# A change to a kernel

A Trainium2 kernel in Tile. Each change is traced through the code before it is run; then its result is given, and at the end why.

## The inputs

From the reference program:

~~~python
D_MODEL = 1024
BATCH = 1
SEQ = 512
DEPTH = 1
GRID_W = 64
CTX_LEN = 256
HEAD_DIM = 64
ATTN_HEADS = 8
ATTN_KV_HEADS = 2
GQA_GROUP = ATTN_HEADS // ATTN_KV_HEADS
RET_HEADS = 8
ATTN_WIDTH = ATTN_HEADS * HEAD_DIM
KV_WIDTH = ATTN_KV_HEADS * HEAD_DIM
RET_WIDTH = RET_HEADS * HEAD_DIM
MIX_WIDTH = ATTN_WIDTH + RET_WIDTH
IN_PROJ_WIDTH = ATTN_WIDTH + 2 * KV_WIDTH + 4 * RET_WIDTH
SPLITS = (ATTN_WIDTH, ATTN_WIDTH + KV_WIDTH, ATTN_WIDTH + 2 * KV_WIDTH,
          ATTN_WIDTH + 2 * KV_WIDTH + RET_WIDTH, ATTN_WIDTH + 2 * KV_WIDTH + 2 * RET_WIDTH,
          ATTN_WIDTH + 2 * KV_WIDTH + 3 * RET_WIDTH)
FFN_HIDDEN = -(-8 * D_MODEL // (3 * 256)) * 256
N_MOD = 6
QBLOCK = 128
RET_CHUNK = 128
ROPE_BASE = 10000.0
ATTN_SCALE = HEAD_DIM ** -0.5
EPS = 1e-6
N_MIXERS = 2
N_HY_LAYERS = (DEPTH + N_MIXERS - 1) // N_MIXERS
N_ML_LAYERS = DEPTH // N_MIXERS
SHORT_W = 3
HY_EMB_BANDS = 16
HY_EMB_DIM = 1 + 2 * HY_EMB_BANDS
HY_FILTER_WIDTH = 64
ML_HEADS = 4
def setup_inputs(seed=0):
    out = dict(first_inputs(seed))
    for name, value in second_inputs(seed + 1).items():
        if name != "x":
            out[name + "_2"] = value
    return out
def setup_inputs(seed=0):
    import zlib
    import numpy as np
    out = dict(_drawn_inputs(seed))
    spreads = {}
    factors = {'g_post_mix': 3.685,
     'g_pre_ffn': 2.929,
     'g_post_ffn': 3.753,
     'q_norm_g': 8.0,
     'k_norm_g': 8.0,
     'mod_b_2': 3.708,
     'norm_g_2': 8.0,
     'final_g_2': 19.845,
     'hy_b_in_2': 8.0,
     'hy_sc_b_2': 8.0,
     'hy_f_b1_2': 8.0,
     'hy_f_b2_2': 8.0,
     'hy_f_b3_2': 7.363,
     'hy_freq_2': 8.0,
     'hy_b_out_2': 200.0,
     'ffn_conv_b_2': 58.98}
    for name, (base, spread) in spreads.items():
        noise = np.random.default_rng([zlib.crc32(name.encode()), seed]).standard_normal(out[name].shape)
        drawn = base * np.exp(spread * noise) if base else spread * noise
        out[name] = jnp.asarray(drawn.astype(out[name].dtype))
    for name, factor in factors.items():
        out[name] = (out[name] * factor).astype(out[name].dtype)
    return out
~~~

## The kernel

This version passes the check below. Parts that the changes do not touch are left out, as marked.

~~~python
import math
from contextlib import ExitStack
import numpy as np
import concourse.bass as bass
from concourse import mybir
from concourse.masks import make_identity
F32 = mybir.dt.float32
F32R = mybir.dt.float32r
AF = mybir.ActivationFunctionType
ALU = mybir.AluOpType
AX = mybir.AxisListType
PSUM = bass.MemoryType.PSUM
DRAM = bass.MemoryType.DRAM
D = 1024
N = 512
NCTX = 256
KD = 8
FH = 2816
EPS = 1e-6
C1 = 6.28125
C2 = 2.0 * math.pi - C1
MAGIC = 12582912.0
PI_LO = 3.1415925
NT4 = 28
NT2 = 12
PARTS1 = ((0, 6), (6, 11))
PARTS2 = ((0, 6), (6, 11))
def build(ctx, tc, d):
    nc = tc.nc
    V, A, G, PE = nc.vector, nc.scalar, nc.gpsimd, nc.tensor
    uid = [0]
    def nm(s):
        uid[0] += 1
        return f"{s}_{uid[0]}"
    const = ctx.enter_context(tc.tile_pool(name="const", bufs=1))
    tmp = ctx.enter_context(tc.tile_pool(name="tmp", bufs=2))
    dram = ctx.enter_context(tc.tile_pool(name="dram", bufs=1, space=DRAM))
    psp = ctx.enter_context(tc.tile_pool(name="psp", bufs=2, space=PSUM))
    def t4(shape, dt=F32):
        return tmp.tile(shape, dt, tag="t4", name=nm("t4"), bufs=NT4)
    def t2(shape, dt=F32):
        return tmp.tile(shape, dt, tag="t2", name=nm("t2"), bufs=NT2)
    def sm(shape, dt=F32):
        return tmp.tile(shape, dt, tag="sm", name=nm("sm"), bufs=12)
    def pa2():
        return psp.tile([128, 2, 512], F32, tag="pa", name=nm("pa"), bufs=2)
    def pb():
        return psp.tile([128, 512], F32, tag="pb", name=nm("pb"), bufs=3)
    def pg():
        return psp.tile([128, 512], F32, tag="pg", name=nm("pg"), bufs=1)
    def f(ap):
        return ap.bitcast(F32)
    def split(hi, lo, src):
        A.activation(hi, src, AF.Copy)
        V.tensor_tensor(lo, src, f(hi), op=ALU.subtract)
    def wload(view, shape, own=True):
        raw = tmp.tile(shape, F32, tag="raw", name=nm("raw"), bufs=4)
        nc.sync.dma_start(out=raw, in_=view)
        if own:
            hi = tmp.tile(shape, F32R, tag="hi", name=nm("hi"), bufs=4)
            lo = tmp.tile(shape, F32R, tag="lo", name=nm("lo"), bufs=4)
        else:
            hi, lo = t4(shape, F32R), t4(shape, F32R)
        split(hi, lo, raw)
        return hi, lo
    def mm3(ps, pairs, start=True, stop=True):
        ops = ([(a, c) for a, b, c, e in pairs] + [(a, e) for a, b, c, e in pairs]
               + [(b, c) for a, b, c, e in pairs])
        for i, (l, r) in enumerate(ops):
            PE.matmul(ps, l, r, start=start and i == 0, stop=stop and i == len(ops) - 1)
    def bcl(a, n):
        return a.rearrange("p (m o) -> p m o", o=1).to_broadcast([a.shape[0], a.shape[1], n])
    def hchunks(n):
        his, los = [], []
        for _ in range(n):
            a = t4([128, 2, 512], F32R)
            his.append(a[:, 0])
            los.append(a[:, 1])
        return his, los
    ident = const.tile([128, 128], F32, name="ident")
    make_identity(nc, ident)
    mhalf = const.tile([128, 8], F32, name="mhalf")
    G.memset(mhalf, -0.5)
    def rstd(out, ms):
        G.tensor_scalar(out, ms, 1.0, EPS, op0=ALU.mult, op1=ALU.add)
        G.tensor_tensor(out, out, mhalf[:, :out.shape[-1]], op=ALU.pow)
    tabs = {}
    def load_tabs(i0, i1):
        raws = {}
        for i in range(i0, i1):
            raws[i] = t2([128, 4, 128])
            nc.sync.dma_start(out=raws[i], in_=d["k_tab"][:, 4 * i:4 * i + 4])
        return raws
    def split_tabs(raws):
        for i, raw in raws.items():
            hl = t4([128, 2, 4, 128], F32R)
            split(hl[:, 0], hl[:, 1], raw)
            tabs[i] = hl
    def tb(i):
        return tabs[i // 4][:, 0, i % 4], tabs[i // 4][:, 1, i % 4]
    def load_tok(src, eng=None):
        t = t4([128, 1024])
        (eng or nc.sync).dma_start(out=t, in_=src)
        return t
    vrows = t2([128, 4, 128])
    nc.sync.dma_start(out=vrows, in_=d["p_rows"].rearrange("(b p) e -> p b e", p=128))
    cols = const.tile([128, 512], F32, name="cols")
    pcol = pb()
    for b in range(4):
        PE.transpose(pcol[:, 128 * b:128 * b + 128], vrows[:, b], ident)
    V.tensor_copy(cols, pcol)
    def col(key, i=0, w=1):
        return cols[:, _ROWS[key] + i:_ROWS[key] + i + w]
    fpar = t4([128, 708])
    for h in range(2):
        nc.sync.dma_start(out=fpar[64 * h:64 * h + 64], in_=d["p_filter"])
    sel12 = const.tile([12, 12, 32], F32, name="sel12")
    V.tensor_copy(sel12, ident[:12, :12].rearrange("p (a o) -> p a o", o=1).to_broadcast([12, 12, 32]))
    selr = const.tile([128, 4, 128], F32, name="selr")
    V.tensor_copy(selr, ident[:, 0:128:32].rearrange("p (a o) -> p a o", o=1).to_broadcast([128, 4, 128]))
    cm = const.tile([128, 2, 8, 32], F32, name="cm")
    V.memset(cm, 0.0)
    csl = const.tile([128, 24], F32, name="csl")
    A.activation(csl, cols[:, 0:24], AF.Silu)
    V.tensor_copy(cm[:, 0, :, 0], csl[:, 0:8])
    V.tensor_copy(cm[:, 0, :, 1], csl[:, 8:16])
    V.tensor_copy(cm[:, 1, :, 0], csl[:, 16:24])
    modc = const.tile([128, 2, 48], F32, name="modc")
    modcc = const.tile([128, 16], F32, name="modcc")
    mrow = {}
    def mod_round(blk, r):
        w = d["w_mod"] if blk == 0 else d["mod_w_2"]
        br = t2([12, 512])
        nc.sync.dma_start(out=br, in_=d["b_mod"] if blk == 0 else d["mod_b_2"])
        ps = pg()
        for k in range(8):
            raws = []
            for h in range(2):
                if blk + r == 0 and k >= 6:
                    raw = t4([128, 1024])
                else:
                    tag = ("raw", "hi", "lo")[k % 3] if blk + r == 0 else "raw"
                    raw = tmp.tile([128, 1024], F32, tag=tag, name=nm("raw"), bufs=4)
                nc.sync.dma_start(out=raw, in_=w[128 * k:128 * k + 128, 2048 * r + 1024 * h:2048 * r + 1024 * h + 1024])
                raws.append(raw)
            for g in range(4):
                PE.matmul(ps[32 * g:32 * g + 32], cm[:, blk, k], raws[g // 2][:, 512 * (g % 2):512 * (g % 2) + 512],
                          start=k == 0, stop=False, tile_position=(0, 32 * g))
            yield
        for g in range(4):
            PE.matmul(ps[32 * g:32 * g + 32], sel12[:, 4 * r + g], br, start=False, stop=True,
                      tile_position=(0, 32 * g))
        ms = tmp.tile([128, 512], F32, tag="ms", name=nm("ms"), bufs=4)
        V.tensor_copy(ms, ps)
        pt = pg()
        for q in range(4):
            PE.transpose(pt[:, 128 * q:128 * q + 128], ms[:, 128 * q:128 * q + 128], ident)
        src = pt.rearrange("p (q g e) -> p g q e", q=4, g=4)
        V.tensor_copy(modc[:, blk, 16 * r:16 * r + 16].rearrange("p (g q) -> p g q", g=4), src[:, :, :, 0])
        if blk == 0 and r == 0:
            V.tensor_copy(modcc.rearrange("p (g q) -> p g q", g=4), src[:, :, :, 1])
        mrow[blk, r] = ms
        yield
    def make_gate(blk, r, g0, gpost):
        dst = t4([128, 1024])
        for h in range(2):
            pg = pb()
            PE.matmul(pg, selr[:, g0 + h], mrow[blk, r], start=True, stop=True)
            o = slice(512 * h, 512 * h + 512)
            if gpost is None:
                A.activation(dst[:, o], pg, AF.Copy)
            else:
                V.tensor_tensor(dst[:, o], pg, gpost[:, o], op=ALU.mult)
        return dst
    scol = const.tile([128, 5, 8], F32, name="scol")
    def make_scale(i, sc, gk, g0=0):
        V.scalar_tensor_tensor(scol[:, i], sc, 1.0, col(gk, g0, 8), op0=ALU.add, op1=ALU.mult)
    wor = []
    def load_wor(ch2):
        t = t4([128, 2, 512])
        for h in range(2):
            src = d["hy_f_wout_2"].rearrange("k (w n) -> k w n", w=2)[:, :, 512 * ch2:512 * ch2 + 512]
            nc.sync.dma_start(out=t[64 * h:64 * h + 64], in_=src)
        wor.append(t)
    first = mod_round(0, 0)
    next(first)
    load_wor(0)
    negt = const.tile([128, 4], F32, name="negt")
    nc.sync.dma_start(out=negt, in_=d["k_negt"])
    delta = t4([128, 1024])
    nc.sync.dma_start(out=delta, in_=d["k_delta"].partition_broadcast(128))
    next(first)
    raws = load_tabs(0, 3)
    for _ in range(6):
        next(first)
    tok_in = {}
    for name, n in (("ctx", 2), ("x", 4)):
        for t in range(n):
            tok_in[name, t] = load_tok(d[name][128 * t:128 * t + 128])
    load_wor(1)
    fbt = fpar[:, 192:196]
    hcur = None
    for l in range(3):
        ps = pb()[:, 0:256]
        for h in range(2):
            p = slice(64 * h, 64 * h + 64)
            if l == 0:
                q = slice(64 * h, 64 * h + 33)
                PE.matmul(ps[p], fpar[q, 0:64], fpar[q, 196 + 256 * h:452 + 256 * h], start=True, stop=True,
                          tile_position=(64 * h, 64 * h))
            else:
                PE.matmul(ps[p], fpar[p, 64 * l:64 * l + 64], hcur[p], start=True, stop=True,
                          tile_position=(64 * h, 64 * h))
# ... lines 214 to 216 left out
        V.tensor_scalar(kq, u, 1.0 / (2.0 * math.pi), MAGIC, op0=ALU.mult, op1=ALU.add)
        V.tensor_scalar(kq, kq, MAGIC, None, op0=ALU.subtract)
        for cst in (C1, C2):
            V.scalar_tensor_tensor(u, kq, -cst, u, op0=ALU.mult, op1=ALU.add)
# ... lines 221 to 231 left out
    kspec = dram.tile([128, 4, 4, 2, 256], F32, name="kspec")
    ones = const.tile([128, 32], F32, name="ones")
    V.memset(ones, 1.0)
    FC = [0, 1, 2, 3]
    FCN = {2: 4, 3: 5}
    FS = [6, 7, 8, 9]
    FSN = {2: 10, 3: 11}
    def fwd_terms(part, name):
        base, neg = (FC, FCN) if part == 0 else (FS, FSN)
        r0 = 0 if name[0] == "P" else 1
        r1 = r0 + 2
        return [(base[r0], r0), (neg[r1] if name[1:] else base[r1], r1)]
    sinv = const.tile([128, 8], F32, name="sinv")
    f_ab, f_in = {}, {}
    def filter_in(q):
        wo = t4([128, 2, 2, 256], F32R)
        split(wo[:, 0], wo[:, 1], wor[q // 2][:, :, 256 * (q % 2):256 * (q % 2) + 256])
        win_ = t4([128, 4, 256])
        for r in range(4):
            A.activation(win_[:, r], delta[:, 256 * q:256 * q + 256], AF.Exp, scale=negt[:, r:r + 1])
        f_in[q] = wo, win_
# ... lines 253 to 262 left out
                            win_[:, r:r + 1].to_broadcast([128, 2, 256]), op=ALU.mult)
            if r == 0:
                V.memset(hv[0:1, 1], 0.0)
            hvs.append(hv)
        for r in range(4):
            sa = t2([128, 2, 256])
            for i, op in enumerate((ALU.add, ALU.subtract)):
                G.tensor_tensor(sa[:, i], hvs[r][:, 0], hvs[r][:, 1], op=op)
            sas.append(sa)
        for r in range(4):
            hl = t4([128, 2, 2, 256], F32R)
            split(hl[:, 0], hl[:, 1], sas[r])
            ab.append(hl)
        for r in range(4):
            av_ = t2([128, 512])
            A.activation(av_, hvs[r].rearrange("p w e -> p (w e)"), AF.Abs)
            avs.append(av_)
        ps = pb()
        for c in range(2):
            for n in range(8):
                PE.matmul(ps[:, 32 * c:32 * c + 32], avs[n // 2][:, 256 * (n % 2) + 128 * c:256 * (n % 2) + 128 * c + 128],
                          ones, start=n == 0, stop=n == 7)
        V.reciprocal(sinv[:, 2 * q:2 * q + 2], ps[:, 0:64:32])
        f_ab[q] = ab
    def filter_dft(q):
        ab = f_ab.pop(q)
        kb = [t4([128, 2, 2, 256]) for _ in range(2)]
        def tr(ps, part, tpart, name):
            mm3(ps, [(tb(ti)[0], tb(ti)[1], ab[r][:, 0, part], ab[r][:, 1, part]) for ti, r in fwd_terms(tpart, name)])
        for i, (pn_, qn_) in enumerate((("P", "Q"), ("P'", "Q'"))):
            ps = pa2()
            for part in range(2):
                o = slice(256 * part, 256 * part + 256)
                tr(ps[:, 0, o], part, part, pn_)
                tr(ps[:, 1, o], part, part if i == 0 else 1 - part, qn_)
            qs_ = t2([128, 512])
            if i == 0:
                A.activation(qs_, ps[:, 1], AF.Copy)
            else:
                A.activation(qs_[:, 0:256], ps[:, 1, 0:256], AF.Copy)
                A.activation(qs_[:, 256:512], ps[:, 1, 256:512], AF.Copy, scale=-1.0)
            for n, op in enumerate((ALU.add, ALU.subtract)):
                V.tensor_tensor(kb[n][:, i].rearrange("p a e -> p (a e)"), ps[:, 0], qs_, op=op)
        for n in range(2):
            nc.sync.dma_start(out=kspec[:, q, 2 * n:2 * n + 2], in_=kb[n])
    for _ in first:
        pass
    make_scale(0, modc[:, 0, 8:16], "g_pre_mix")
    make_scale(1, modcc[:, 8:16], "g_pre_mix")
    def fillers1():
        yield from mod_round(0, 1)
        yield from mod_round(0, 2)
        make_scale(2, modc[:, 0, 32:40], "g_pre_ffn")
    def fillers2():
        for r in range(3):
            yield from mod_round(1, r)
        make_scale(3, modc[:, 1, 8:16], "norm_g", 0)
        make_scale(4, modc[:, 1, 32:40], "norm_g", 8)
    filler = [fillers1(), fillers2()]
    def fill(i, n=1):
        for _ in range(n):
            next(filler[i], None)
    class NormT:
        def __init__(self, scale, bias, hi, lo):
            self.scale, self.bias, self.hi, self.lo, self.xh = scale, bias, hi, lo, {}
        def tile(self, t, src, keep=True):
            ss = sm([128, 2])
            xn = t4([128, 1024]) if keep else src
            junk = tmp.tile([128, 1024], F32, tag="junk", name=nm("junk"), bufs=1)
            A.activation(junk, src, AF.Square, scale=1.0 / 32, accum_out=ss[:, 0:1])
            rstd(ss[:, 1:2], ss[:, 0:1])
            V.tensor_scalar(xn, src, ss[:, 1:2], None, op0=ALU.mult)
            self.xh[t] = xn
        def pair(self, t):
            scale, bias = self.scale, self.bias
            o = slice(128 * (t - 1), 128 * (t - 1) + 256)
            for c0 in range(0, 8, 2):
                ps = pb()
                for c in range(c0, c0 + 2):
                    for u in range(2):
                        p0 = 256 * (c - c0) + 128 * u
                        PE.transpose(ps[:, p0:p0 + 128], self.xh[t - 1 + u][:, 128 * c:128 * c + 128], ident)
                hf = t2([128, 512])
                for c in range(c0, c0 + 2):
                    pc = ps[:, 256 * (c - c0):256 * (c - c0) + 256]
                    hc = hf[:, 256 * (c - c0):256 * (c - c0) + 256]
                    A.activation(self.hi[c][:, o], pc, AF.Identity, bias=bias[:, c:c + 1], scale=scale[:, c:c + 1])
                    V.tensor_scalar(hc, pc, scale[:, c:c + 1], bias[:, c:c + 1], op0=ALU.mult, op1=ALU.add)
                    eng = G if c0 % 4 == 2 else V
                    eng.tensor_tensor(self.lo[c][:, o], hc, f(self.hi[c][:, o]), op=ALU.subtract)
    c_hi, c_lo = [], []
    for _ in range(4):
        t = t4([128, 2, 2, 256], F32R)
        c_hi += [t[:, 0, i] for i in range(2)]
        c_lo += [t[:, 1, i] for i in range(2)]
    split_tabs(raws)
    filter_in(0)
    for q in range(5):
        if q < 3:
            filter_in(q + 1)
        if q < 4:
            filter_taps(q)
        if q > 0:
            filter_dft(q - 1)
    ntc = NormT(scol[:, 1], modcc[:, 0:8], c_hi, c_lo)
    for t in range(2):
        ntc.tile(t, tok_in["ctx", t], keep=False)
    h_hi, h_lo = hchunks(8)
    nt = NormT(scol[:, 0], modc[:, 0, 0:8], h_hi, h_lo)
    for t in range(4):
        nt.tile(t, tok_in["x", t], keep=False)
# ... lines 374 to 378 left out
    pbc = const.tile([128, 144], F32, name="pbc")
# ... lines 380 to 386 left out
    rpos = const.tile([128, 4], F32, name="rpos")
    nc.sync.dma_start(out=rpos, in_=d["k_rpos"])
    lg = const.tile([128, 2, 8], F32, name="lg")
    A.activation(lg, pbc[:, 128:144].rearrange("p (a e) -> p a e", a=2), AF.Exp)
    V.tensor_scalar(lg, lg, -1.0, None, op0=ALU.mult)
    qdec = const.tile([128, 8, 2], F32, name="qdec")
    kdec = const.tile([128, 8, 2], F32, name="kdec")
    for i in range(2):
        A.activation(qdec[:, :, i], lg[:, i], AF.Exp, scale=rpos[:, i:i + 1])
        A.activation(kdec[:, :, i], lg[:, i], AF.Exp, scale=rpos[:, 2 + i:3 + i])
    V.tensor_scalar(kdec, kdec, 0.125, None, op0=ALU.mult)
    cdec = const.tile([128, 8], F32, name="cdec")
    for i in range(2):
# ... lines 400 to 411 left out
    def proj(c0, w, toks):
        out = {}
        big = [pa2(), pa2()]
        for t in toks:
            out[t] = pb() if t in ("c0", "c1") else big[t // 2][:, t % 2]
        ks = 1024 // w
        for k0 in range(0, 8, ks):
            wh, wl = wload(win[:, k0:k0 + ks, c0:c0 + w], [128, ks, w])
            for t in toks:
                xh, xl, u = (c_hi, c_lo, int(t[1])) if t in ("c0", "c1") else (h_hi, h_lo, t)
                s = slice(128 * u, 128 * u + 128)
                mm3(out[t][:, :w], [(xh[k0 + k][:, s], xl[k0 + k][:, s], wh[:, k], wl[:, k]) for k in range(ks)],
                    start=k0 == 0, stop=k0 + ks == 8)
        return out
    def rope_apply(out, src, cosb, sinb, nh):
        s3 = src.rearrange("p (h e) -> p h e", h=nh)
        bc = lambda a: a.rearrange("p (o e) -> p o e", o=1).to_broadcast([128, nh, 64])
        a = t2([128, nh, 64])
        b = t2([128, nh, 64])
        V.tensor_tensor(a, s3, bc(cosb), op=ALU.mult)
        V.tensor_tensor(b, s3, bc(sinb), op=ALU.mult)
        G.tensor_tensor(out[:, :, 0:32], a[:, :, 0:32], b[:, :, 32:64], op=ALU.subtract)
        G.tensor_tensor(out[:, :, 32:64], b[:, :, 0:32], a[:, :, 32:64], op=ALU.add)
    def T4(dst, src_of, eng=None):
        pt = pb()
        for c in range(4):
            PE.transpose(pt[:, 128 * c:128 * c + 128], src_of(c), ident)
        A.activation(dst, pt.rearrange("p (c e) -> p c e", c=4), AF.Copy)
    ALLT = ["c0", "c1", 0, 1, 2, 3]
    vr = [t4([128, 2, 512]) for _ in range(2)]
    vrc = t4([128, 2, 512])
    vch = lambda k: vrc[:, int(k[1])] if k in ("c0", "c1") else vr[k // 2][:, k % 2]
    pv = proj(1792, 512, ALLT)
    for t in ALLT:
        A.activation(vch(t), pv[t], AF.Copy)
    kT = [t4([128, 4, 256]) for _ in range(2)]
    st = [t4([128, 2, 512]) for _ in range(2)]
    stn = lambda n: st[n // 2][:, n % 2]
    pk = proj(1280, 512, ["c0", "c1", 0, 3, 1, 2])
    kfb = {}
    cur = [None]
    def state_step(s, cf, cb):
        ps = pb()
# ... lines 455 to 465 left out
        if s < 4:
# ... lines 467 to 469 left out
            A.activation(stn(4 - s)[64:128], cur[0][64:128], AF.Copy)
        else:
            V.tensor_tensor(stn(3)[0:64], dec[0:64], ps[0:64], op=ALU.add)
            V.tensor_tensor(stn(0)[64:128], dec[64:128], ps[64:128], op=ALU.add)
    for ta, tb_, steps in (("c0", "c1", (0, 1)), (0, 3, (2,)), (1, 2, (3, 4))):
        for t in (ta, tb_):
            ps = pk[t]
            kfb[t] = t4([128, 8, 2, 64])
            if t in ("c0", "c1"):
                for i in range(2):
                    V.tensor_tensor(kfb[t][:, :, i], ps.rearrange("p (h e) -> p h e", h=8), bcl(kdec[:, :, i], 64), op=ALU.mult)
            else:
                kn = t2([128, 8, 64])
                rope_apply(kn, ps, rope[:, 0, t], rope[:, 1, t], 8)
                for i in range(2):
                    G.tensor_tensor(kfb[t][:, :, i], kn, bcl(kdec[:, :, i], 64), op=ALU.mult)
                T4(kT[t // 2][:, :, 128 * (t % 2):128 * (t % 2) + 128],
                   lambda c: kn[:, 2 * c:2 * c + 2].rearrange("p h e -> p (h e)"))
        for i, s in enumerate(steps):
            state_step(s, ta if i == 0 else tb_, tb_ if i == 0 else ta)
    pq = proj(768, 512, [0, 1, 2, 3])
    qn, qT, qfT = {}, {}, {}
    for t in range(4):
        qn_ = t2([128, 8, 64])
        rope_apply(qn_, pq[t], rope[:, 0, t], rope[:, 1, t], 8)
        qT[t] = t2([128, 4, 128])
        T4(qT[t], lambda c: qn_[:, 2 * c:2 * c + 2].rearrange("p h e -> p (h e)"))
        qfb = t4([128, 8, 2, 64])
        for i in range(2):
            G.tensor_tensor(qfb[:, :, i], qn_, bcl(qdec[:, :, i], 64), op=ALU.mult)
        qfT[t] = t4([128, 8, 128])
        for hh in range(2):
            T4(qfT[t][:, 4 * hh:4 * hh + 4], lambda c: qfb[:, 4 * hh + c].rearrange("p i e -> p (i e)"))
    rhl = [t4([128, 2, 4, 128], F32R) for _ in range(4)]
    r_hi = [lambda t, c=c: rhl[t][:, 0, c] for c in range(4)]
    r_lo = [lambda t, c=c: rhl[t][:, 1, c] for c in range(4)]
    pg_ = proj(2304, 512, [0, 1, 2, 3])
    sgate = [t4([128, 2, 512]) for _ in range(2)]
# ... lines 508 to 510 left out
    def r_score(t):
        am = t4([128, 8, 128])
        for hh in range(2):
            pt = pb()
            for c in range(4):
                p0 = 64 * hh
                PE.matmul(pt[:, 128 * c:128 * c + 128], kT[t // 2][p0:p0 + 64, c, 128 * (t % 2):128 * (t % 2) + 128],
                          qT[t][p0:p0 + 64, c], start=True, stop=True)
            V.tensor_tensor(am[:, hh:8:2], pt.rearrange("p (c e) -> p c e", c=4), mask[:, hh:8:2], op=ALU.mult)
        ams[t] = am
    def r_out(t):
        po = pb()
        for h in range(8):
            s = slice(64 * h, 64 * h + 64)
            PE.matmul(po[:, s], ams[t][:, h], vr[t // 2][:, t % 2, s], start=True, stop=False)
            PE.matmul(po[:, s], qfT[t][:, h], stn(t)[:, s], start=False, stop=True)
        o3 = po.rearrange("p (h e) -> p h e", h=8)
        mu = sm([128, 3, 8])
        V.tensor_reduce(mu[:, 0], o3, axis=AX.X, op=ALU.add)
        V.tensor_scalar(mu[:, 0], mu[:, 0], 1.0 / 64, None, op0=ALU.mult)
        oc = t2([128, 8, 64])
        V.tensor_tensor(oc, o3, bcl(mu[:, 0], 64), op=ALU.subtract)
        sq = t2([128, 8, 64])
        A.activation(sq, oc, AF.Square, scale=0.125)
        V.tensor_reduce(mu[:, 1], sq, axis=AX.X, op=ALU.add)
        rstd(mu[:, 2], mu[:, 1])
        sg = sgate[t // 2][:, t % 2]
        G.tensor_tensor(oc, oc, bcl(mu[:, 2], 64), op=ALU.mult)
        V.tensor_tensor(sg, sg, oc.rearrange("p h e -> p (h e)"), op=ALU.mult)
    def r_trans(t):
        sg = sgate[t // 2][:, t % 2]
        pt = pb()
        for c in range(4):
            PE.transpose(pt[:, 128 * c:128 * c + 128], sg[:, 128 * c:128 * c + 128], ident)
        hl = rhl[t]
        p3 = pt.rearrange("p (c e) -> p c e", c=4)
        A.activation(hl[:, 0], p3, AF.Copy)
        V.tensor_tensor(hl[:, 1], p3, f(hl[:, 0]), op=ALU.subtract)
    akT = [[t4([128, 2, 384], F32R) for _ in range(2)] for _ in range(2)]
    av = [t4([128, 3, 2, 128], F32R) for _ in range(2)]
    pkv = proj(512, 256, ALLT)
    def akv(t):
        ps = pkv[ALLT[t]]
        ss = sm([128, 2, 2])
        sq = t2([128, 128])
        A.activation(sq, ps[:, 0:128], AF.Square, scale=0.125)
        V.tensor_reduce(ss[:, 0], sq.rearrange("p (h e) -> p h e", h=2), axis=AX.X, op=ALU.add)
        rstd(ss[:, 1], ss[:, 0])
        kn = t2([128, 2, 64])
        if t < 2:
            V.tensor_tensor(kn, ps[:, 0:128].rearrange("p (h e) -> p h e", h=2),
                            qkg[:, 1].rearrange("p (o e) -> p o e", o=1).to_broadcast([128, 2, 64]), op=ALU.mult)
        else:
            rope_apply(kn, ps[:, 0:128], ropeg[:, 1, 0, t - 2], ropeg[:, 1, 1, t - 2], 2)
        kf = t2([128, 2, 64])
        V.tensor_tensor(kf, kn, bcl(ss[:, 1], 64), op=ALU.mult)
        kk = t2([128, 2, 2, 2, 64], F32R)
        A.activation(kk[:, :, 0], kf.rearrange("p h (o e) -> p h o e", o=1).to_broadcast([128, 2, 2, 64]), AF.Copy)
        for i in range(2):
            V.tensor_tensor(kk[:, :, 1, i], kf, f(kk[:, :, 0, 0]), op=ALU.subtract)
        pt = pb()
        for g in range(2):
            for l in range(2):
                o = 256 * g + 128 * l
                PE.transpose(pt[:, o:o + 128], f(kk[:, g, l]).rearrange("p i e -> p (i e)"), ident)
        for g in range(2):
            A.activation(akT[g][t // 3][:, :, 128 * (t % 3):128 * (t % 3) + 128],
                         pt[:, 256 * g:256 * g + 256].rearrange("p (l e) -> p l e", l=2), AF.Copy)
        vps = ps[:, 128:256].rearrange("p (h e) -> p h e", h=2)
        va = av[t // 3][:, t % 3]
        A.activation(va[:, :, 0:64], vps, AF.Copy)
        V.tensor_tensor(va[:, :, 64:128], vps, f(va[:, :, 0:64]), op=ALU.subtract)
    r_score(0)
    r_out(0)
    r_score(1)
    for t in range(6):
        akv(t)
        if t == 1:
            r_out(1)
            r_score(2)
        if t == 3:
            r_trans(0)
            r_out(2)
            r_score(3)
        fill(0)
    aqT = [t4([128, 2, 512], F32R) for _ in range(4)]
    paq = proj(0, 512, [0, 1, 2, 3])
    def aq(t):
        ps = paq[t]
        ss = sm([128, 2, 8])
        sq = t2([128, 512])
        A.activation(sq, ps, AF.Square, scale=0.125)
        V.tensor_reduce(ss[:, 0], sq.rearrange("p (h e) -> p h e", h=8), axis=AX.X, op=ALU.add)
        rstd(ss[:, 1], ss[:, 0])
        qn_ = t2([128, 8, 64])
        rope_apply(qn_, ps, ropeg[:, 0, 0, t], ropeg[:, 0, 1, t], 8)
        qf = t2([128, 8, 64])
        V.tensor_tensor(qf, qn_, bcl(ss[:, 1], 64), op=ALU.mult)
        qs = t4([128, 8, 128], F32R)
        A.activation(qs[:, :, 0:64], qf, AF.Copy)
        V.tensor_tensor(qs[:, :, 64:128], qf, f(qs[:, :, 0:64]), op=ALU.subtract)
        for hh in range(2):
            pt = pb()
            for c in range(4):
                PE.transpose(pt[:, 128 * c:128 * c + 128], f(qs[:, 4 * hh + c]), ident)
            for c2 in range(2):
                A.activation(aqT[2 * hh + c2][:, :, 128 * t:128 * t + 128],
                             pt[:, 256 * c2:256 * c2 + 256].rearrange("p (c e) -> p c e", c=2), AF.Copy)
    aq(0)
    r_trans(1)
    r_out(3)
    aq(1)
    r_trans(2)
    aq(2)
    r_trans(3)
    aq(3)
    def rowvec(key):
        t = t4([128, 1024])
        nc.sync.dma_start(out=t, in_=d[key].partition_broadcast(128))
        return t
    m_hi, m_lo = hchunks(4)
    att = {}
    steps = [(h, qh, u) for h in range(8) for qh in range(2) for u in range(2)]
    pns, pTs = {}, {}
    def a_score(h, qh, u):
        g, t = h // 4, 2 * qh + u
        s2 = pa2()
        for kh in range(2):
            for l in range(2):
                PE.matmul(s2[:, kh, 0:384], aqT[h // 2][:, h % 2, 128 * t:128 * t + 128], akT[g][kh][:, l],
                          start=l == 0, stop=l == 1)
        mx = sm([128, 4])
        V.tensor_reduce(mx[:, 0:1], s2[:, :, 0:384], axis=AX.XY, op=ALU.max)
        V.tensor_scalar(mx[:, 1:2], mx[:, 0:1], -0.125, None, op0=ALU.mult)
        pn = t4([128, 2, 384])
        A.activation(pn, s2[:, :, 0:384], AF.Exp, bias=mx[:, 1:2], scale=0.125, accum_out=mx[:, 2:3])
        V.reciprocal(mx[:, 3:4], mx[:, 2:3])
        G.tensor_scalar(pn, pn, mx[:, 3:4], 1.0, op0=ALU.mult, op1=ALU.mult)
        pns[h, qh, u] = pn
    def a_trans(h, qh, u):
        if u == 0:
            pTs[h, qh] = [[t4([128, 3, 256], F32R) for _ in range(2)] for _ in range(2)]
        pT = pTs[h, qh]
        pn = pns.pop((h, qh, u))
        for kh in range(2):
            pt = pb()
            for c in range(3):
                PE.transpose(pt[:, 128 * c:128 * c + 128], pn[:, kh, 128 * c:128 * c + 128], ident)
            p3 = pt[:, :384].rearrange("p (c e) -> p c e", c=3)
            o = slice(128 * u, 128 * u + 128)
            A.activation(pT[kh][0][:, :, o], p3, AF.Copy)
            V.tensor_tensor(pT[kh][1][:, :, o], p3, f(pT[kh][0][:, :, o]), op=ALU.subtract)
    def a_out(h, qh):
        pT = pTs.pop((h, qh))
        if h % 2 == 0 and qh == 0:
            att[h // 2] = t2([128, 512])
        po = pb()[:, 0:256]
        n = 0
        for i in range(2):
            for kc in range(6):
                PE.matmul(po, av[kc // 3][:, kc % 3, h // 4], pT[kc // 3][i][:, kc % 3], start=n == 0, stop=n == 11)
                n += 1
        lo = t2([64, 256])
        A.activation(lo, po[64:128], AF.Copy)
        V.tensor_tensor(att[h // 2][64 * (h % 2):64 * (h % 2) + 64, 256 * qh:256 * qh + 256], po[0:64], lo, op=ALU.add)
        if h % 2 == 1 and qh == 1:
            split(m_hi[h // 2], m_lo[h // 2], att.pop(h // 2))
    LAG = 2
    for i in range(len(steps) + LAG + 1):
        if i < len(steps):
            a_score(*steps[i])
        if 0 <= i - LAG < len(steps):
            a_trans(*steps[i - LAG])
        if i - LAG - 1 >= 0 and steps[i - LAG - 1][2] == 1:
            a_out(*steps[i - LAG - 1][:2])
        if i % 2 == 1:
            fill(0)
    fill(0, 99)
    def at(a, t):
        return a(t) if callable(a) else a[:, 128 * t:128 * t + 128]
    def out_mm(ps, w, hi, lo, k0, t, nk):
        mm3(ps, [(at(hi[k0 + k], t), at(lo[k0 + k], t), w[0][:, k], w[1][:, k]) for k in range(2)],
            start=k0 == 0, stop=k0 + 2 == nk)
    def out_load(view, k, hf):
        return wload(view[:, k:k + 2, 512 * hf:512 * hf + 512], [128, 2, 512])
    def out_part(view, hi, lo, nk, n0, finish):
        for hf in range(2):
            big = pa2()
            po = [big[:, 0], big[:, 1]]
            if hf == 0:
                big = pa2()
                po += [big[:, 0], big[:, 1]]
            else:
                po += [pb(), pb()]
            for k0 in range(0, nk, 2):
                w = out_load(view, n0 + k0, hf)
                for t in range(4):
                    out_mm(po[t], w, hi, lo, k0, t, nk)
                if k0 % 4 == 2:
                    fill(1)
            for t in range(4):
                finish(t, hf, po[t])
    def out_last(view, hi, lo, nk, n0, finish):
        po = [[pb(), pb()], [pb(), pg()]]
        for p in range(2):
            if p == 1:
                for t in range(2):
                    big = pa2()
                    po.append([big[:, 0], big[:, 1]])
            for k0 in range(0, nk, 2):
                ws = [out_load(view, n0 + k0, hf) for hf in range(2)]
                for t in (2 * p, 2 * p + 1):
                    for hf in range(2):
                        out_mm(po[t][hf], ws[hf], hi, lo, k0, t, nk)
                if p == 1 and k0 in (0, 2):
                    finish(k0 // 2, po[k0 // 2])
        for t in (2, 3):
            finish(t, po[t])
    gate = make_gate(0, 1, 0, rowvec("g_post_mix"))
    xt = [load_tok(d["x"][128 * t:128 * t + 128]) for t in range(4)]
    f_hi, f_lo = hchunks(8)
    nt0 = NormT(scol[:, 2], modc[:, 0, 24:32], f_hi, f_lo)
    xsave = dram.tile([512, 1024], F32, name="xsave")
    def finish(t, po):
        ss = sm([128, 4])
        for h in range(2):
            junk = t2([128, 512])
            A.activation(junk, po[h], AF.Square, scale=1.0 / 32, accum_out=ss[:, h:h + 1])
        V.tensor_scalar(ss[:, 2:3], ss[:, 0:1], ss[:, 1:2], EPS, op0=ALU.add, op1=ALU.add)
        G.tensor_tensor(ss[:, 3:4], ss[:, 2:3], mhalf[:, 0:1], op=ALU.pow)
        for h in range(2):
            o = slice(512 * h, 512 * h + 512)
            g_ = t2([128, 512])
            V.scalar_tensor_tensor(g_, po[h], ss[:, 3:4], gate[:, o], op0=ALU.mult, op1=ALU.mult)
            V.tensor_tensor(xt[t][:, o], xt[t][:, o], g_, op=ALU.add)
        nc.sync.dma_start(out=xsave[128 * t:128 * t + 128], in_=xt[t])
        nt0.tile(t, xt[t])
        if t == 1:
            nt0.pair(1)
    out_last(d["w_out"].rearrange("(k p) n -> p k n", p=128), m_hi + r_hi, m_lo + r_lo, 8, 0, finish)
    def up_pair(view, c0, hi, lo, ps):
        for k0 in range(0, 8, 4):
            wh, wl = wload(view[:, k0:k0 + 4, c0:c0 + 256], [128, 4, 256])
            for i in range(2):
                s = slice(128 * i, 128 * i + 128)
                mm3(ps[i], [(wh[:, k, s], wl[:, k, s], hi[k0 + k], lo[k0 + k]) for k in range(4)],
                    start=k0 == 0, stop=k0 == 4)
            if k0 == 0:
                fill(1)
        return ps
    def up_first(view, cs, hi, lo, pss, mid):
        ws = [[wload(view[:, k0:k0 + 4, c0:c0 + 256], [128, 4, 256]) for k0 in (0, 4)] for c0 in cs]
        for th in range(2):
            o = slice(256 * th, 256 * th + 256)
            for w, ps in zip(ws, pss):
                for i in range(2):
                    s = slice(128 * i, 128 * i + 128)
                    mm3(ps[i][:, o], [(w[k // 4][0][:, k % 4, s], w[k // 4][1][:, k % 4, s], hi[k][:, o], lo[k][:, o])
                                      for k in range(8)])
            if th == 0:
                mid()
    def pairs_ps():
        big = pa2()
        return [big[:, 0], big[:, 1]], [pb(), pb()]
    def ffn(hi, lo, w_up, w_dn, act, part_done, start, finish, parts, mid):
        upv = w_up.rearrange("(k p) n -> p k n", p=128)
        dnv = w_dn.rearrange("(k p) n -> p k n", p=128)
        for part, (p0, p1) in enumerate(parts):
            nch = 2 * (p1 - p0)
            hh, hl = [], []
            for jp in range(p0, p1):
                a_, b_ = hchunks(2)
                hh += a_
                hl += b_
                cs = (FH + 256 * jp, 256 * jp)
                pss = pairs_ps()
                if jp == 0:
                    up_first(upv, cs, hi, lo, pss, mid)
                else:
                    for c0, ps in zip(cs, pss):
                        up_pair(upv, c0, hi, lo, ps)
                if jp == 0:
                    fill(1, 2)
                for i in range(2):
                    j = 2 * jp + i
                    act(j, pss[1][i], pss[0][i], hh[j - 2 * p0], hl[j - 2 * p0])
            if part == len(parts) - 1:
                fill(1, 99)
                start()
                out_last(dnv, hh, hl, nch, 2 * p0, finish)
            else:
                out_part(dnv, hh, hl, nch, 2 * p0, part_done)
    def act1(j, ap, bp, oh, ol):
        s = t2([128, 512])
        A.activation(s, ap, AF.Silu)
        V.tensor_tensor(s, s, bp, op=ALU.mult)
        split(oh, ol, s)
    y, un = {}, {}
    u_hi, u_lo = [], []
    nt1 = NormT(scol[:, 3], modc[:, 1, 0:8], u_hi, u_lo)
    def part1(t, hf, ps):
        if hf == 0:
            y[t] = t4([128, 1024])
        A.activation(y[t][:, 512 * hf:512 * hf + 512], ps, AF.Copy)
    def start1():
        un["gate"] = make_gate(0, 2, 2, rowvec("g_post_ffn"))
        un["x"] = [load_tok(xsave[128 * t:128 * t + 128]) for t in range(4)]
    def finish1(t, po):
        ss = sm([128, 2])
        for h in range(2):
            o = slice(512 * h, 512 * h + 512)
            V.tensor_tensor(y[t][:, o], po[h], y[t][:, o], op=ALU.add)
        junk = tmp.tile([128, 1024], F32, tag="junk", name=nm("junk"), bufs=1)
        A.activation(junk, y[t], AF.Square, scale=1.0 / 32, accum_out=ss[:, 0:1])
        rstd(ss[:, 1:2], ss[:, 0:1])
        V.scalar_tensor_tensor(y[t], y[t], ss[:, 1:2], un["gate"], op0=ALU.mult, op1=ALU.mult)
        V.tensor_tensor(y[t], un["x"][t], y[t], op=ALU.add)
        nc.sync.dma_start(out=xsave[128 * t:128 * t + 128], in_=y[t])
        nt1.tile(t, y[t])
        if t == 1:
            h, l = hchunks(8)
            u_hi.extend(h)
            u_lo.extend(l)
            nt1.pair(1)
    ffn(f_hi, f_lo, d["w_ffn_in"], d["w_ffn_out"], act1, part1, start1, finish1, PARTS1, lambda: nt0.pair(3))
    split_tabs(load_tabs(0, 6))
    hin = d["hy_w_in_2"].rearrange("(k p) n -> p k n", p=128)
    cbias = const.tile([128, 24], F32, name="cbias")
    V.tensor_tensor(cbias, col("sc_w", 24, 24), col("hy_b_in", 0, 24), op=ALU.mult)
    V.tensor_tensor(cbias, cbias, col("sc_b", 0, 24), op=ALU.add)
    def hy_conv(ps, cidx, out):
        pr = t2([128, 512])
        A.activation(pr, ps, AF.Identity, bias=col("hy_b_in", cidx))
        A.activation(out, ps, AF.Identity, bias=cbias[:, cidx:cidx + 1], scale=col("sc_w", 24 + cidx))
        V.scalar_tensor_tensor(out[:, 1:512], pr[:, 0:511], col("sc_w", cidx), out[:, 1:512], op0=ALU.mult, op1=ALU.add)
        V.scalar_tensor_tensor(out[:, 0:511], pr[:, 1:512], col("sc_w", 48 + cidx), out[:, 0:511], op0=ALU.mult, op1=ALU.add)
    z = {}
    def hy_z(cp):
        cs = (1024 + 256 * cp, 2048 + 256 * cp)
        pss = pairs_ps()
        if cp == 0:
            up_first(hin, cs, u_hi, u_lo, pss, lambda: nt1.pair(3))
        else:
            for c0, ps in zip(cs, pss):
                up_pair(hin, c0, u_hi, u_lo, ps)
# ... lines 856 to 864 left out
    def hy_x0(cp):
        big = pa2()
        p0 = up_pair(hin, 256 * cp, u_hi, u_lo, [big[:, 0], big[:, 1]])
        h, l = hchunks(2)
        for i in range(2):
            c = 2 * cp + i
            a_ = t2([128, 512])
            hy_conv(p0[i], c, a_)
            V.tensor_tensor(a_, a_, z[cp][:, i], op=ALU.mult)
            split(h[i], l[i], a_)
        o_hi.extend(h)
        o_lo.extend(l)
    IC0, IC1, IC2, IC2N, IC3, IS0N, IS1N, IS2, IS2N, IS3, IS3N, IC1N = range(12, 24)
    def hy_long(cb):
# ... lines 879 to 891 left out
        def trz(ps, name):
            for pt_ in range(2):
                mm3(ps[:, 256 * pt_:256 * pt_ + 256],
                    [(tb(ti)[0], tb(ti)[1], zT[0][:, r], zT[1][:, r]) for ti, r in fwd_terms(pt_, name)])
        Z = [t4([128, 2, 512]) for _ in range(2)]
        Zk = lambda k: Z[k // 2][:, k % 2]
        pp = pa2()
        trz(pp[:, 0], "P")
# ... lines 900 to 913 left out
        Y = [t4([128, 2, 2, 256]) for _ in range(2)]
        Yk = lambda k: Y[k // 2][:, k % 2]
        for k in (0, 2, 1, 3):
            t_ = t2([128, 2, 256])
# ... lines 918 to 924 left out
        E = []
# ... lines 926 to 961 left out
    for cp in range(1, 4):
        hy_x0(cp)
    gate1 = make_gate(1, 1, 0, None)
    bo = rowvec("hy_b_out_2")
    G.tensor_tensor(bo, bo, gate1, op=ALU.mult)
# ... lines 967 to 972 left out
    def finish_h(t, po):
        for h in range(2):
            o = slice(512 * h, 512 * h + 512)
            g_ = t2([128, 512])
            V.tensor_tensor(g_, po[h], gate1[:, o], op=ALU.mult)
            V.tensor_tensor(xt[t][:, o], xt[t][:, o], g_, op=ALU.add)
        nt2.tile(t, xt[t])
        if t == 1:
            nt2.pair(1)
    out_last(d["hy_w_out_2"].rearrange("(k p) n -> p k n", p=128), o_hi, o_lo, 8, 0, finish_h)
    def cw(tap, j):
        i = 22 * tap + j
        return col("conv_w", i) if i < 99 else col("conv_w2", i - 99)
    def act2(j, ap, gp, oh, ol):
        acc = t2([128, 512])
# ... lines 988 to 1001 left out
        split(oh, ol, acc)
    gate2 = make_gate(1, 2, 2, None)
    fg = rowvec("final_g_2")
    def part2(t, hf, ps):
        o = slice(512 * hf, 512 * hf + 512)
        g_ = t2([128, 512])
        V.tensor_tensor(g_, ps, gate2[:, o], op=ALU.mult)
        G.tensor_tensor(xt[t][:, o], xt[t][:, o], g_, op=ALU.add)
    def finish2(t, po):
        for h in range(2):
            o = slice(512 * h, 512 * h + 512)
            g_ = t2([128, 512])
            V.tensor_tensor(g_, po[h], gate2[:, o], op=ALU.mult)
            V.tensor_tensor(xt[t][:, o], xt[t][:, o], g_, op=ALU.add)
        ss = sm([128, 2])
        junk = t4([128, 1024])
        A.activation(junk, xt[t], AF.Square, scale=1.0 / 32, accum_out=ss[:, 0:1])
        rstd(ss[:, 1:2], ss[:, 0:1])
        V.scalar_tensor_tensor(junk, xt[t], ss[:, 1:2], fg, op0=ALU.mult, op1=ALU.mult)
        nc.sync.dma_start(out=d["out"][128 * t:128 * t + 128], in_=junk)
    ffn(f_hi, f_lo, d["ffn_w_up_2"], d["ffn_w_down_2"], act2, part2, lambda: None, finish2, PARTS2, lambda: nt2.pair(3))
def _constants():
    f4 = np.float32
    tok = np.arange(N)
    inv = np.power(f4(10000.0), -np.arange(16, dtype=f4) / f4(16)).astype(f4)
    ang = np.concatenate([(tok // 64).astype(f4)[:, None] * inv, (tok % 64).astype(f4)[:, None] * inv], -1).astype(f4)
    cos, sin = np.cos(ang).astype(f4), np.sin(ang).astype(f4)
    perm = (4 * np.arange(128)[None, :] + np.arange(4)[:, None]).reshape(-1)
    t = np.linspace(0.0, 1.0, N).astype(f4)
    w = (f4(2.0 * math.pi) * np.arange(N, dtype=f4) / f4(N)).astype(f4)
    bands = np.linspace(1e-4, 15.0, 16).astype(f4)
    bw = (bands[None, :] * w[:, None]).astype(f4)
    pos = np.concatenate([t[:, None], np.cos(bw), -np.sin(bw)], -1).astype(f4)
    delta = np.abs(np.linspace(math.log(1e-2) / 1.5, math.log(1e-2) / 0.3, D)).astype(f4)
    j = np.arange(128)
    diff = (j[None, :] - j[:, None]).astype(f4)
    dist = np.stack([np.maximum(diff, 0), np.maximum(-diff, 0), 0.125 * (diff >= 0), 0.125 * (diff <= 0)], 1).astype(f4)
    rpos = np.stack([j + 1, 128 - j, 127 - j, j], 1).astype(f4)
    fr = np.arange(128)
    C, S = [], []
    for r in range(4):
        n = 4 * np.arange(128) + r
        th = np.pi * ((2 * fr[None, :] + 1) * n[:, None] % 2048) / 1024.0
        C.append(np.cos(th))
        S.append(np.sin(th))
# ... lines 1047 to 1057 left out
_ROWS = {
# ... lines 1059 to 1061 left out
_SHAPES = {
# ... lines 1063 to 1068 left out
def _arrays(inputs):
    g = lambda k: np.asarray(inputs[k])
    k = _constants()
    a = {name: np.ascontiguousarray(g(name)).reshape(shape) for name, shape in _SHAPES.items()}
# ... lines 1073 to 1094 left out
def kernel(**inputs):
# ... lines 1096 to 1100 left out
    for name, a in arrays.items():
        d[name[3:]] = nc.dram_tensor(name, a.shape, mybir.dt.from_np(a.dtype), kind="ExternalInput").ap()
    d["out"] = nc.dram_tensor("out_0", (N, D), F32, kind="ExternalOutput").ap()
# ... lines 1104 to 1108 left out
~~~

## The check

Each version is built for the chip and then run in the instruction-level simulator with its race detector on. The run must end, and the outputs must be finite and agree with the reference within bounds. A version can fail by a data race, a semaphore race, a deadlock, NaN or inf, wrong values, a read of memory that it has not written, or a refusal by the build. The simulator fills memory that was never written with NaN and refuses most reads of bytes that still belong to an earlier tile. Tile gives a tile its slot at its first write; tiles of one tag take their slots in the order in which the code first writes them, while other ready work may be reordered; a deadlock over slots is found when the kernel is built.

## Change 1, to the kernel above

~~~diff
--- before.py
+++ after.py
@@ -22,6 +22,8 @@
 MAGIC = 12582912.0
 PI_LO = 3.1415925
 NT4 = 28
+FA = lambda i: 1
+NEND = 99
 NT2 = 12
 PARTS1 = ((0, 6), (6, 11))
 PARTS2 = ((0, 6), (6, 11))
@@ -150,7 +152,7 @@
         for g in range(4):
             PE.matmul(ps[32 * g:32 * g + 32], sel12[:, 4 * r + g], br, start=False, stop=True,
                       tile_position=(0, 32 * g))
-        ms = tmp.tile([128, 512], F32, tag="ms", name=nm("ms"), bufs=4)
+        ms = t2([128, 512]) if r == 0 else tmp.tile([128, 512], F32, tag="ms", name=nm("ms"), bufs=4)
         V.tensor_copy(ms, ps)
         pt = pg()
         for q in range(4):
@@ -159,7 +161,8 @@
         V.tensor_copy(modc[:, blk, 16 * r:16 * r + 16].rearrange("p (g q) -> p g q", g=4), src[:, :, :, 0])
         if blk == 0 and r == 0:
             V.tensor_copy(modcc.rearrange("p (g q) -> p g q", g=4), src[:, :, :, 1])
-        mrow[blk, r] = ms
+        if r > 0:
+            mrow[blk, r] = ms
         yield
     def make_gate(blk, r, g0, gpost):
         dst = t4([128, 1024])
@@ -309,19 +312,19 @@
         pass
     make_scale(0, modc[:, 0, 8:16], "g_pre_mix")
     make_scale(1, modcc[:, 8:16], "g_pre_mix")
-    def fillers1():
+    def fillers():
         yield from mod_round(0, 1)
         yield from mod_round(0, 2)
         make_scale(2, modc[:, 0, 32:40], "g_pre_ffn")
-    def fillers2():
         for r in range(3):
             yield from mod_round(1, r)
         make_scale(3, modc[:, 1, 8:16], "norm_g", 0)
         make_scale(4, modc[:, 1, 32:40], "norm_g", 8)
-    filler = [fillers1(), fillers2()]
-    def fill(i, n=1):
+        yield
+    filler = fillers()
+    def fill(n=1):
         for _ in range(n):
-            next(filler[i], None)
+            next(filler, None)
     class NormT:
         def __init__(self, scale, bias, hi, lo):
             self.scale, self.bias, self.hi, self.lo, self.xh = scale, bias, hi, lo, {}
@@ -592,7 +595,7 @@
             r_trans(0)
             r_out(2)
             r_score(3)
-        fill(0)
+        fill()
     aqT = [t4([128, 2, 512], F32R) for _ in range(4)]
     paq = proj(0, 512, [0, 1, 2, 3])
     def aq(t):
@@ -683,9 +686,8 @@
             a_trans(*steps[i - LAG])
         if i - LAG - 1 >= 0 and steps[i - LAG - 1][2] == 1:
             a_out(*steps[i - LAG - 1][:2])
-        if i % 2 == 1:
-            fill(0)
-    fill(0, 99)
+        fill(FA(i))
+    fill(NEND)
     def at(a, t):
         return a(t) if callable(a) else a[:, 128 * t:128 * t + 128]
     def out_mm(ps, w, hi, lo, k0, t, nk):
@@ -707,7 +709,7 @@
                 for t in range(4):
                     out_mm(po[t], w, hi, lo, k0, t, nk)
                 if k0 % 4 == 2:
-                    fill(1)
+                    fill()
             for t in range(4):
                 finish(t, hf, po[t])
     def out_last(view, hi, lo, nk, n0, finish):
@@ -756,7 +758,7 @@
                 mm3(ps[i], [(wh[:, k, s], wl[:, k, s], hi[k0 + k], lo[k0 + k]) for k in range(4)],
                     start=k0 == 0, stop=k0 == 4)
             if k0 == 0:
-                fill(1)
+                fill()
         return ps
     def up_first(view, cs, hi, lo, pss, mid):
         ws = [[wload(view[:, k0:k0 + 4, c0:c0 + 256], [128, 4, 256]) for k0 in (0, 4)] for c0 in cs]
@@ -790,12 +792,12 @@
                     for c0, ps in zip(cs, pss):
                         up_pair(upv, c0, hi, lo, ps)
                 if jp == 0:
-                    fill(1, 2)
+                    fill(2)
                 for i in range(2):
                     j = 2 * jp + i
                     act(j, pss[1][i], pss[0][i], hh[j - 2 * p0], hl[j - 2 * p0])
             if part == len(parts) - 1:
-                fill(1, 99)
+                fill(99)
                 start()
                 out_last(dnv, hh, hl, nch, 2 * p0, finish)
             else:
~~~

### Trace

1. The hunks, in order.
 - Constants: `FA = lambda i: 1` and `NEND = 99`; no memory.
 - `mod_round`: `ms` comes from tag "t2" when `r == 0`, else from tag "ms" (bufs=4); both are [128, 512] F32.
 - `mod_round`: `mrow[blk, r]` is stored only for `r > 0`.
 - `fillers1` and `fillers2` become one generator with a trailing `yield`; `fill` loses its index argument.
 - Call sites: `fill()` in the akv loop, `fill(FA(i))` every attention iteration, `fill(NEND)` after it, then `fill()`, `fill()`, `fill(2)`, `fill(99)` in later code. The work touched is that of `mod_round`: tags "raw", "t2", "ms", "pg", and `modc`, `scol`.

2. Where do the five rounds now run? Each `mod_round` yields 8 times in the `k` loop and once at the end, so 9; five rounds give 45 and the trailing yield makes 46. The akv loop takes 6 steps. The attention loop has `len(steps) + LAG + 1` = 32 + 2 + 1 = 35 iterations, so 41 steps are taken at its end. `fill(99)` takes the remaining 5 and exhausts the generator. Before the change, block 1 rounds ran during the FFN. Every later fill is `next(filler, None)` on a finished generator and issues nothing.

3. Does tag "ms" have enough slots now that block 1 rounds precede `make_gate(0, 1, ...)`? Readers of `mrow` in order are `make_gate(0, 1, 0, ...)`, `make_gate(0, 2, 2, ...)` in `start1`, `make_gate(1, 1, 0, None)`, and `make_gate(1, 2, 2, None)`. All four tiles are written before the first of these readers. With six tiles in four slots, the fifth write would have waited on a release behind it. The printed conditional sends (0,0) and (1,0) to "t2", so "ms" receives exactly (0,1), (0,2), (1,1), (1,2): four tiles, four slots, and no reuse at all. No write waits for a release here.

4. Is a missing `mrow` key read? The keys read are the four just listed, each with r of 1 or 2. The `r > 0` test stores all four. `mrow[0, 0]` and `mrow[1, 0]` have no printed reader, and `make_gate` is the only place that indexes the dictionary.

5. Does the r == 0 `ms` in "t2" live too long or jam that tag's first-write order? Its write is `V.tensor_copy(ms, ps)` and its last reads are the four `PE.transpose(pt[...], ms[...], ident)` just after, so it is short-lived. 512 fp32 is 2048 bytes, the size of existing t2 tiles such as `t2([128, 4, 128])`.
 For (0,0), the first 8 `next(first)` calls have traced k = 0 to 7; the `ms` write comes at `for _ in first: pass`. Live t2 tiles there include `br` and three `raws` of `load_tabs(0, 3)`, plus ones of the filter code, some of it left out. Its inputs are `ps`, fed by `cm`, weight loads and an earlier `br`; none of these needs a t2 tile written later. Twelve slots leave room, and the write cannot be in a cycle with a later t2 tile.

6. The (1,0) `ms` falls in the attention loop. Rounds (0,1) and (0,2) take 18 steps; 6 are in akv, so (1,0)'s work starts at loop iteration 12 (19th step) and its `ms` is written at the 27th step, i = 20. Live t2 tiles then: one `br`, `ms`, one `att[h // 2]`, and up to a few `lo`. That is well under 12. `att` is released by `split(m_hi..., att.pop(h // 2))`, which needs only `lo` and `po` and nothing from the filler. No cycle over t2.

7. Can tag "raw" stall? Each `k` step takes two "raw" tiles of 4; `blk + r == 0` is true only for (0,0), so block 1 uses "raw" alone. The attention loop has no `wload`, and each pair is released by its matmuls, which need `cm`, `raws` and the `pg` bank. The first `out_last` loads come after `fill(NEND)` in code order and wait for those releases, which are all earlier work.

8. Does "pg" (bufs=1) clash? Within a round `ps` holds the bank through 8 steps, then `V.tensor_copy(ms, ps)` reads it out, and `pt = pg()` takes the bank and is read by the `modc` copies. The next round's `ps` follows. The other taker is `out_last`: `po = [[pb(), pb()], [pb(), pg()]]`. Its first call is for `w_out`, after `fill(NEND)`, so no open round holds the bank across it. If the generator were unfinished there, a later fill inside would need "pg" while `po[1][1]` held it; the count of 46 against 6 + 35 + 99 closes that. The local `pg = pb()` in `make_gate` is in its own scope.

9. PSUM accumulation: does interleaving attention matmuls break a group? The Trainium skill says that a start matmul clears written-bits for its bank and the quadrants it writes. The four groups use `ps[32 * g:32 * g + 32]`, one quadrant each, and attention takes "pa" and "pb", which are other banks (4 + 3 + 1 = 8). The groups do not disturb each other. A VectorE read of `ps` meeting a matmul in the bank would collide; `pt` is a new tile of the same slot, whose first write waits for the release that follows the copy.

10. Are `scol` and `modc` written before use? `make_scale(2, modc[:, 0, 32:40])` follows round (0,2), which writes columns 32:48. `make_scale(3, ...)` and `(4, ...)` read `modc[:, 1, 8:16]` and `32:40`, from rounds (1,0) and (1,2). When the 45th step returns, round (1,2) has traced its `modc` copy; the 46th resumes into both scales, then yields. So all is traced before `nt0` uses `scol[:, 2]` and long before `nt1` uses `scol[:, 3]`. `make_scale(2)` likewise comes when the 19th step resumes. `modc` slices differ per block and round, so earlier bias values are not overwritten.

11. Signatures: `fill(2)` matches the earlier `fill(1, 2)` count, and `fill(99)` the other. Partly left-out functions such as `hy_z` could hold a call that does not show; the printed calls all fit `fill(n=1)`. Every operand and engine in `mod_round` is as it was except the tag of `ms`, an fp32 SBUF tile either way. No tag grows in count or size, so space is unchanged.

12. Weighing: the riskiest new access is the write of `ms` for (1,2) before `make_gate(0, 1, ...)` has read (0,1). The line `ms = t2([128, 512]) if r == 0 else ...` closes it by leaving exactly four tiles for four slots. Arithmetic is the same operations on the same data, only earlier. No step found a fault; the remaining doubt is in left-out lines and the scheduling of t2. The forecast is a pass.

Verdict before the run: it passes the check (chance of passing: 93 in 100).

### Result

The version passed the check.

## Why change 1 passed

A near version deadlocked:

~~~text
DeadlockException: Deadlock detected!
Tile pg_858_4130 (needed by I-4161, InstMatmult from kernel.py::72) is waiting for a slot of tag 'pg' of pool 'psp' (bufs=1); all of that tag's slots are held by pg_763_3775.
Tile hi_886_4279 (needed by I-4281, InstActivation from kernel.py::56) is waiting for a slot of tag 'hi' of pool 'tmp' (bufs=4); all of that tag's slots are held by hi_863_4139, hi_869_4175, hi_875_4211, hi_881_4247.
Tile raw_921_4439 (needed by I-4440, InstDMACopy from kernel.py::60) is waiting for a slot of tag 'raw' of pool 'tmp' (bufs=4); all of that tag's slots are held by raw_885_4277, raw_888_4283, raw_899_4334, raw_902_4340.
[cut]
~~~

From that version to this one:

~~~diff
--- before.py
+++ after.py
@@ -23,6 +23,6 @@
 PI_LO = 3.1415925
 NT4 = 28
-FA = lambda i: i%2
-NEND = 2
+FA = lambda i: 1
+NEND = 99
 NT2 = 12
 PARTS1 = ((0, 6), (6, 11))
~~~

The easiest place to break was tag "pg", with `bufs=1`. `mod_round` holds its `ps = pg()` from the first matmul until `V.tensor_copy(ms, ps)` in its ninth step, and the first `out_last` takes the same tag in `po = [[pb(), pb()], [pb(), pg()]]`. No round may be open there with weight loads still to be traced, since its "raw" tiles would be first written after those of `out_last`. In this version `FA` gives 35 steps and akv 6, so 41; `NEND = 99` takes the other 5 of 46, and the round's bank can be released using only earlier work.

In the near version, `i%2` over 35 iterations gives 17, and 6 + 17 + 2 = 25. Rounds (0,1) and (0,2) take 18, so round (1,0) has done k = 0 to 6 and stays open. Its k = 7 comes from the next `fill(2)`, in `ffn`, behind `out_last`. The message has pg_858 waiting while pg_763 holds the slot: likely `po[1][1]` and round (1,0)'s `ps`. The full "hi" and "raw" slots fit the rest: `out_last` cannot use up its weights, and the raw tiles for k = 7 must be first written after those of `out_last`.

The deciding rule is the stated slot rule: tiles of one tag are first written in code order. With the code's one-slot "pg", that makes the cycle.

On a chip. No chip run of this version is shown, and a pass in the simulator leaves that open.

The trace in hindsight. Step 8 decided it, by the count 46 against 6 + 35 + 99. Its counterfactual is false: "a later fill inside would need "pg" while `po[1][1]` held it". `out_last` contains no fill, and the message shows the reverse: the earlier tile held the slot and the later one waited.

Step 3 is false in "the fifth write would have waited on a release behind it". With six "ms" tiles, (0,0) and (1,0) have no reader after their transposes, so the fifth and sixth could take those freed slots (not run). Step 12 repeats this by ranking the "ms" line as the riskiest point. Step 5 rested partly on left-out filter code, and step 11 left `hy_z` open; the pass settles both for the simulator. The other counts, 41, 5 and i = 20, recount correctly.

To carry over. When generator-driven work that holds a one-slot tag between steps is rescheduled, count its steps up to the next other user of that tag and check that no holder is left open there with its remaining work traced later.
